# A change to a kernel

A Trainium2 kernel in raw Bass. Each change is traced through the code before it is run; then its result is given, and at the end why.

## The inputs

From the reference program:

~~~python
D_MODEL = 1024
BATCH = 1
SEQ = 512
DEPTH = 2
DEC_BATCH = 8
DEC_SEQ = 8
PAST_LEN = 2048
PAGE_SIZE = 128
N_MIXERS = 2
N_CONV = (DEPTH + 1) // 2
N_ATTN = DEPTH // 2
E_CONV = D_MODEL
CONV_WIDTH = 31
HEAD_DIM = 64
N_HEADS = D_MODEL // HEAD_DIM
E_ATTN = N_HEADS * HEAD_DIM
GROUPS = ((128, 1), (512, 4), (2048, 16))
N_GROUPS = len(GROUPS)
MAX_DIL = 16
Q_BLOCK = 128
ALPHA = (2.0 * DEPTH) ** 0.25
BETA = (8.0 * DEPTH) ** -0.25
LN_EPS = 1e-5
NEG_INF = -1e30
kernel_name = "gated_conformer_conv_dilated_swa_deepnorm_step"
_drawn_inputs = setup_inputs
def setup_inputs(seed: int = 0) -> dict:
    key = jax.random.key(seed)
    ks = jax.random.split(key, 20)
    f32 = jnp.float32
    nrm = lambda k, s: jax.random.normal(k, s, f32)
    kv_shape = lambda w: (N_ATTN, DEC_BATCH, min(w, PAST_LEN), 2, N_HEADS, HEAD_DIM)
    return {
        "x_prompt": nrm(ks[0], (BATCH, SEQ, D_MODEL)),
        "x_sample": nrm(ks[1], (DEC_BATCH, DEC_SEQ, D_MODEL)),
        "cache_kv_w128_d1": nrm(ks[2], kv_shape(GROUPS[0][0])),
        "cache_kv_w512_d4": nrm(ks[3], kv_shape(GROUPS[1][0])),
        "cache_kv_w2048_d16": nrm(ks[4], kv_shape(GROUPS[2][0])),
        "state_conv": 0.5 * nrm(ks[5], (N_CONV, DEC_BATCH, CONV_WIDTH - 1, E_CONV)),
        "conv_w_in": nrm(ks[6], (N_CONV, D_MODEL, 3 * E_CONV)) * D_MODEL ** -0.5,
        "conv_dw_w": nrm(ks[7], (N_CONV, CONV_WIDTH, E_CONV)) * CONV_WIDTH ** -0.5,
        "conv_dw_b": 0.02 * nrm(ks[8], (N_CONV, E_CONV)),
        "conv_ln_g": 1.0 + 0.02 * nrm(ks[9], (N_CONV, E_CONV)),
        "conv_ln_b": 0.02 * nrm(ks[10], (N_CONV, E_CONV)),
        "conv_w_out": nrm(ks[11], (N_CONV, E_CONV, D_MODEL)) * (E_CONV ** -0.5 * BETA),
        "attn_w_in": nrm(ks[12], (N_ATTN, D_MODEL, (3 * N_GROUPS + 1) * E_ATTN)) * D_MODEL ** -0.5,
        "attn_w_out": nrm(ks[13], (N_ATTN, E_ATTN, D_MODEL)) * (E_ATTN ** -0.5 * BETA),
        "norm_g": 1.0 + 0.02 * nrm(ks[14], (DEPTH, D_MODEL)),
        "norm_b": 0.02 * nrm(ks[15], (DEPTH, D_MODEL)),
    }
def setup_inputs(seed=0):
    import zlib
    import numpy as np
    out = dict(_drawn_inputs(seed))
    spreads = {}
    factors = {'conv_dw_b': 8.0, 'conv_ln_g': 8.0, 'conv_ln_b': 8.0}
    for name, (base, spread) in spreads.items():
        noise = np.random.default_rng([zlib.crc32(name.encode()), seed]).standard_normal(out[name].shape)
        drawn = base * np.exp(spread * noise) if base else spread * noise
        out[name] = __import__('jax').numpy.asarray(drawn.astype(out[name].dtype))
    for name, factor in factors.items():
        out[name] = (out[name] * factor).astype(out[name].dtype)
    return out
~~~

## The kernel

This version passes the check below. Parts that the changes do not touch are left out, as marked.

~~~python
from contextlib import ExitStack
import concourse.bass as bass
from concourse import mybir
import numpy as np
F32 = mybir.dt.float32
F32R = mybir.dt.float32r
ALU = mybir.AluOpType
ACT = mybir.ActivationFunctionType
P = 128
D = 1024
KC = D // P
SEQ = 512
NB = 8
NQ = 8
NS = NB * NQ
NT = NS + SEQ
NCL = 4
W = 31
HALO = W - 1
HD = 64
# ... lines 21 to 23 left out
HG = 4
TILES = 1 + 4 + 8
GROUP_OF = [0] + [1] * 4 + [2] * 8
FIRST_OF = (0, 1, 5)
# ... lines 28 to 36 left out
N_OUT0 = U_IN0
# ... lines 38 to 56 left out
SPLIT = NS + 2 * P
# ... lines 58 to 61 left out
IB = P // NCL
BW = 4 * P
KEY_AT = (P, 0, 0, 0)
HELD = 4
# ... lines 66 to 76 left out
END_Z = (6, 7, 0, 1, 2, 3)
# ... lines 78 to 82 left out
Z_AT = [CONV_UNITS.index(("z", j)) for j in range(KC)]
END_AT = Z_AT[END_Z[0]]
# ... lines 85 to 87 left out
AHEAD = 2
SLOTS = 6
VALUE_TAP = 10
def build(nc, d, o):
    with ExitStack() as ctx:
        def sb(name, shape, dt=F32, where=ctx):
            return where.enter_context(nc.sbuf_tensor(name, shape, dt))
        def sem(name):
            return ctx.enter_context(nc.semaphore(name))
        act_hi = sb("act_hi", [P, KC, NT], F32R)
        act_lo = sb("act_lo", [P, KC, NT], F32R)
        with ExitStack() as whole:
            res = sb("res", [P, KC, NT], where=whole)
# ... lines 101 to 105 left out
        ones = sb("ones", [P, P])
# ... lines 107 to 112 left out
        with ExitStack() as lay0:
            with ExitStack() as early:
                u_in = sb("u_in", [P, KC, UW], where=early)
                prod = sb("prod", [P, NS, W], where=early)
                bands = sb("bands", [P, 2, NCL, PACKS, IB], where=early)
                tap_rep = sb("tap_rep", [P, NCL, VR], where=early)
                odd_sum = sb("odd_sum", [P, 2, SEQ], where=early)
                ident32 = sb("ident32", [P, IB], where=early)
            mid_hi = sb("mid_hi", [P, KC, NT], F32R, where=lay0)
            mid_lo = sb("mid_lo", [P, KC, NT], F32R, where=lay0)
            neg_mean = sb("neg_mean", [P, NT], where=lay0)
            std = sb("std", [P, NT], where=lay0)
            rstd = sb("rstd", [P, NT], where=lay0)
            beyond = sb("beyond", [P, 1120], where=lay0)
            with ExitStack() as copied_u:
                u_rep = sb("u_rep", [P, NCL, UR], where=copied_u)
            zs = sb("zs", [P, KC, NT], where=lay0)
            sg = sb("sg", [P, 2, NT], where=lay0)
            sq = sb("sq", [P, 2, NT], where=lay0)
# ... lines 132 to 137 stand in the diff
            ys = sb("ys", [P, KC, NS], where=tail)
            ys_sq = sb("ys_sq", [P, KC, NS], where=tail)
            neg_mean1 = sb("neg_mean1", [P, SEQ], where=tail)
            std1 = sb("std1", [P, SEQ], where=tail)
            rstd1 = sb("rstd1", [P, SEQ], where=tail)
            sq1 = sb("sq1", [P, 2, SEQ], where=tail)
            x_all = sb("x_all", [P, SEQ], where=tail)
            y_norm = sb("y_norm", [P, 5, NS], where=tail)
        with ExitStack() as lay1:
            qT = sb("qT", [P, NG, SEQ], where=lay1)
# ... lines 148 to 150 left out
            zT = sb("zT", [P, SEQ], where=lay1)
            probs = sb("probs", [P, HELD, BW], where=lay1)
            probsT = sb("probsT", [P, 2, 4, NCL, NCL, IB], where=lay1)
# ... lines 154 to 171 left out
        pair = [ctx.enter_context(nc.psum_tensor(f"pair{x}", [P, 1024], F32)) for x in "ABCD"]
        A, B, C, DD = pair
# ... lines 174 to 194 left out
        conv = sem("conv")
        conv_done = sem("conv_done")
        conv_ready = sem("conv_ready")
        prod_done = sem("prod_done")
        sconv = sem("sconv")
        conv_shift_sum = sem("conv_shift_sum")
        conv_shift_ready = sem("conv_shift_ready")
        conv_sq = sem("conv_sq")
# ... lines 203 to 208 stand in the diff
        conv_cent = sem("conv_cent")
        conv_scaled = sem("conv_scaled")
        conv_act = sem("conv_act")
        gated = sem("gated")
        mid_hi_done = sem("mid_hi_done")
        mid_split = sem("mid_split")
        out_part = sem("out_part")
        out_done = sem("out_done")
# ... lines 217 to 313 left out
        def _(sp):
# ... lines 315 to 328 left out
            def store_u(j):
                sp.wait_ge(u_done, 2 * j + 2)
                sp.wait_ge(state_in, 16)
                sp.dma_start(o["conv_p"][:, j, :], u_in[:, j, SEQ:SEQ + HALO]).then_inc(u_stored, 16)
                sp.dma_start(o["conv_s"][:, j, :], u_in[:, j, US + NQ * NB:UW]).then_inc(u_stored, 16)
            def load_x(h):
                sp.dma_start(res[:, 2 * h:2 * h + 2, :], d["xT"][:, 2 * h:2 * h + 2, :]).then_inc(x_in[h], 16)
# ... lines 336 to 342 left out
            def load_masks():
                for c in range(NCL):
                    rows = slice(c * IB, (c + 1) * IB)
                    near = d["mask_p"][IB:2 * IB, c, 0:NCL * P].rearrange("p (c i) -> p c i", c=NCL)
                    for back in range(2):
                        sp.dma_start(mask_p[rows, back, :].rearrange("p (c i) -> p c i", c=NCL),
                                     near[:, :, back * IB:(back + 1) * IB]).then_inc(consts_in[2], 16)
# ... lines 350 to 452 left out
        def _(pe):
            def unit(n, s, src_hi, src_lo):
                pe.wait_ge(w_split, LAND + n + 1)
                for k in range(KC):
                    for q, (w, x) in enumerate(((w_hi, src_hi), (w_hi, src_lo), (w_lo, src_hi))):
                        first, last = k == 0 and q == 0, k == KC - 1 and q == 2
                        lhs = w[:, s, k * P:(k + 1) * P]
                        pe.matmul(tok(s, 0, SPLIT), lhs, x[:, k, 0:SPLIT], start=first, stop=last)
                        mm = pe.matmul(tok(s, SPLIT, NT), lhs, x[:, k, SPLIT:NT], start=first, stop=last)
                mm.then_inc(proj_done, 1)
            def product(out, p, k, q, hi, lo_):
                w = (hi_of(p), hi_of(p), lo_of(p))[q]
                x = (hi, lo_, hi)[q]
                first, last = k == 0 and q == 0, k == KC - 1 and q == 2
                lhs = w[:, k * P:(k + 1) * P]
                pe.matmul(tok(out, 0, SPLIT), lhs, x[:, k, 0:SPLIT], start=first, stop=last)
                return pe.matmul(tok(out, SPLIT, NT), lhs, x[:, k, SPLIT:NT], start=first, stop=last)
            def released(p):
# ... lines 471 to 473 left out
                elif kind == "value":
                    pe.wait_ge(u_done, 2 * j + 2)
                elif j in MIDS:
# ... lines 477 to 479 left out
            def conv_unit(p):
# ... lines 481 to 483 left out
                for k in range(KC):
                    if p == 0:
                        pe.wait_ge(x_split, k + 1)
                    for q in range(3):
                        mm = product(p % 2, p, k, q, act_hi, act_lo)
                mm.then_inc(proj_done, 1)
            def conv_taps(j):
                pe.wait_ge(bands_done, j + 1)
                pe.wait_ge(rep_in, 16 * NCL * (j + 1))
                if j:
                    pe.wait_ge(conv_done, j)
                for m in range(PACKS):
                    for g in range(NCL):
# ... lines 497 to 517 stand in the diff
                if j == 2:
                    pe.wait_ge(conv_done, 1)
                    pe.wait_ge(sconv, 2)
                    pe.matmul(C[:, 0:SEQ], ones[:, :], res[:, 0, NS:NT], start=True, stop=True)
                    pe.matmul(DD[:, 512:512 + NS], ones[:, :], res[:, 0, 0:NS], start=True, stop=True)\
                        .then_inc(conv_shift_sum, 1)
# ... lines 524 to 543 stand in the diff
            for k in range(KC):
                pe.wait_ge(mid_split, k + 1)
                for m in (2, 3, 0, 1) if k < KC - 1 else range(4):
                    if k == 0 and m < 2:
                        pe.wait_ge(silu_done, KC - 1 + m)
                    for q in range(3):
                        mm = product(m, N_OUT0 + m, k, q, mid_hi, mid_lo)
                    if k == KC - 1:
                        mm.then_inc(proj_done, 1)
            def out_sum_of(x, of, first, last):
                pe.matmul(tok(x, 0, SPLIT), ones[:, :], of[:, 0:SPLIT], start=first, stop=last)
                return pe.matmul(tok(x, SPLIT, NT), ones[:, :], of[:, SPLIT:NT], start=first, stop=last)
            for m in range(4, KC):
                pe.wait_ge(w_split, LAND + N_OUT0 + m + 1)
                pe.wait_ge(out_part, m - 3 if m < 6 else m - 1)
                for k in range(KC):
                    for q in range(3):
                        mm = product(m % 2, N_OUT0 + m, k, q, mid_hi, mid_lo)
                mm.then_inc(proj_done, 1)
                if m == 4:
                    pe.wait_ge(out_done, 1)
                    pe.wait_ge(out_part, 3)
                    out_sum_of(2, res[:, 0, :], True, True).then_inc(shift_sum, 1)
# ... lines 567 to 572 left out
            out_sum_of(2, res[:, KC - 1, :], False, True).then_inc(out_sum, 1)
            for k in (KC - 2, KC - 1):
                pe.wait_ge(out_sq, k + 1)
                mm = out_sum_of(3, sq[:, k % 2, :], False, k == KC - 1)
            mm.then_inc(out_sqsum, 1)
# ... lines 578 to 581 left out
            for ks in (*((k,) for k in range(KC - 2)), (KC - 2, KC - 1)):
                pe.wait_ge(y_split, ks[-1] + 1)
                for m in range(4):
                    for k in ks:
                        for q in range(3):
                            mm = product(m, N_IN1 + m, k, q, act_hi, act_lo)
                    if ks[-1] == KC - 1:
                        mm.then_inc(proj_done, 1)
            for i in (1, 3, 4, 5):
                pe.wait_ge(consts_in[i], 16)
            def tile_ready(hg, t):
                T = hg * TILES_HG + t
                pe.wait_ge(tile_in[T % RING], (T // RING + 1) * 16)
            def score_rows(t, S, cols, first, last, keys):
                for ch in range(2):
                    for b in range(4):
                        mm = pe.matmul(S[32 * b:32 * b + 32, cols],
# ... lines 599 to 601 left out
            def key_tiles(hg, bh, lo_, hi_):
                last = hg == HG - 1
                S = (A, C)[bh] if last else pair[2 + bh]
# ... lines 605 to 622 left out
            def turn_rows(hg, bh, T):
# ... lines 624 to 626 left out
                for g in range(NG):
                    mm = pe.transpose(T[0:NS, 512 + g * P:512 + (g + 1) * P],
                                      s_probs[:, bh, NG * P + g * NS:NG * P + (g + 1) * NS], ident[:, :])
                mm.then_inc(spt_done, 1)
            def value_tiles(hg, bh, lo_, hi_):
                last = hg == HG - 1
# ... lines 633 to 637 left out
                for t in range(lo_, hi_):
# ... lines 639 to 642 left out
                    for b in range(4):
                        mm = pe.matmul(C[32 * b:32 * b + 32, at:at + 2 * P], p_col[:, t, 32 * b:32 * b + 32],
                                       ring[:, (hg * TILES_HG + tt) % RING, b * 2 * P:(b + 1) * 2 * P],
                                       start=t == 0, stop=t == TILES - 1)
                    mm.then_inc(tile_used, 1)
# ... lines 648 to 651 left out
            def rows_to_columns(hg, bh):
# ... lines 653 to 656 left out
                for ch in range(2):
                    mm = pe.matmul(C[:, at + ch * 4 * NQ:at + (ch + 1) * 4 * NQ], o_own(bh)[:, ch * P:(ch + 1) * P],
                                   pick[:, :], start=True, stop=True)
                mm.then_inc(sot_done, 1)
            def turn_probs(chunk, b):
                for h in range(2):
                    u = 2 * b + h
                    T = turned_bank(b, h)
# ... lines 665 to 667 left out
                    for at in range(KEY_AT[b], BW, P):
                        mm = pe.transpose(T[:, at:at + P], probs[:, u % HELD, at:at + P], ident[:, :])
                    mm.then_inc(pt_done, 1)
# ... lines 671 to 677 left out
            def mix_classes(chunk):
                for g in range(1, NG):
                    for c in range(NCL):
                        for h in range(2):
                            mm = pe.matmul(DD[HD * h:HD * h + HD, c * P:(c + 1) * P], v_nat[:, g, c, HD * h:HD * h + HD],
                                           probsT[:, h, 1 + g, c, :, :].rearrange("p b i -> p (b i)"),
                                           start=False, stop=g == NG - 1 and c == NCL - 1, skip_group_check=True)
                mm.then_inc(o_done, 1)
# ... lines 686 to 692 left out
            def group(hg, first):
# ... lines 694 to 699 left out
                def scores(ch, b):
                    chunk = hg * 2 + ch
                    S = [score_bank(ch, b, h) for h in range(2)]
# ... lines 703 to 719 left out
                    for g in range(1, NG):
                        for c in range(NCL):
                            at = NS + c * P
                            for h in range(2):
                                mm = pe.matmul(S[h][c * IB:(c + 1) * IB, (1 + g) * P:(2 + g) * P],
# ... lines 725 to 794 left out
            def prompt_half(m, half):
# ... lines 796 to 800 left out
                for k in range(half * KC // 2, (half + 1) * KC // 2):
                    if m == 0:
                        pe.wait_ge(mid1_split[k % 2], k // 2 + 1)
                    for q, (w, x) in enumerate(((w_hi, mid1_hi[:, k, :]), (w_hi, mid1_lo(k)), (w_lo, mid1_hi[:, k, :]))):
                        mm = pe.matmul(unit_bank(m), w[:, s, k * P:(k + 1) * P], x,
                                       start=k == 0 and q == 0, stop=k == KC - 1 and q == 2)
                if half:
                    mm.then_inc(proj_done, 1)
            def sample_unit(m, ks):
                for k in ks:
# ... lines 811 to 814 left out
                    mm = pe.matmul(DD[:, m * NS:(m + 1) * NS], w, res[:, k, 0:NS], start=m == 0 and k == 0,
# ... lines 816 to 842 left out
            pe.matmul(DD[:, 512:512 + SEQ], ones[:, :], x_all[:, :], start=True, stop=True).then_inc(ln_sum, 1)
            for m in range(LAND + 1, KC):
                mm = sample_unit(m, (KC - 2, KC - 1))
            mm.then_inc(proj_done, 1)
            for k in range(KC):
                pe.wait_ge(ln_sq, k + 1)
                pe.matmul(A[:, 0:SEQ], ones[:, :], sq1[:, k % 2, :], start=k == 0, stop=k == KC - 1).then_inc(ln_sqsum, 1)
            pe.wait_ge(sample_out, 4)
            pe.matmul(A[:, 512:512 + NS], ones[:, :], y_norm[:, 0, :], start=True, stop=True).then_inc(ln_sum, 1)
            pe.wait_ge(sample_out, 8)
            pe.matmul(A[:, 512 + NS:512 + 2 * NS], ones[:, :], y_norm[:, 2, :], start=True, stop=True).then_inc(ln_sqsum, 1)
        @block.scalar
        def _(act):
            def split_hi(base, it, per, m):
# ... lines 857 to 860 left out
                act.activation(w_hi[:, m % 2, :], landing[:, m % LAND, :], ACT.Copy).then_inc(hi_done, 1)
            def hi0(p):
                act.wait_ge(w_landed[p % LAND], (p // LAND + 1) * 16)
                if p >= SLOTS:
                    act.wait_ge(proj_done, p - SLOTS + 1)
                act.activation(hi_of(p), landing[:, p % LAND, :], ACT.Copy).then_inc(hi_done, 1)
            hi0(0)
            for k in range(KC):
                if k % 2 == 0:
                    act.wait_ge(x_in[k // 2], 16)
                act.activation(act_hi[:, k, :], res[:, k, :], ACT.Copy).then_inc(x_hi, 1)
                if k == 3:
                    hi0(1)
            act.wait_ge(consts_in[0], 16)
            act.wait_ge(consts_in[1], 16)
            def sample_products(j, lo_, hi_):
                if lo_ == 0:
                    act.wait_ge(u_done, 2 * j + 2)
                    if j:
                        act.wait_ge(sconv, 2 * j - 1)
                    else:
                        act.wait_ge(state_in, 16)
                for w in range(lo_, hi_):
                    act.activation(prod[:, :, w], u_in[:, j, US + w * NB:US + w * NB + NS], ACT.Copy,
                                   scale=vec[:, j, w:w + 1]).then_inc(prod_done, 1)
            def conv_square(j):
                if j < 2:
                    act.wait_ge(conv_ready, j + 1)
# ... lines 889 to 895 stand in the diff
                act.activation(zs[:, j, :], tok(Z_AT[j] % 2), ACT.Copy).then_inc(z_done, 1)
            def load_table(func):
                act.activation(warm[:, :], vec[:, 0, V_EPS:V_EPS + 1], func)
            def z_silu(j):
                act.wait_ge(proj_done, Z_AT[j] + 1)
                act.activation(zs[:, j, :], tok(Z_AT[j] % 2), ACT.Silu).then_inc(silu_done, 1)
            for j in range(KC):
                hi0(GATE_AT[j] + AHEAD)
# ... lines 904 to 907 left out
                hi0(VALUE_AT[j] + AHEAD)
                if j == 2:
                    act.wait_ge(conv_shift_sum, 1)
                    act.activation(shift[:, NS:NT], C[:, 0:SEQ], ACT.Copy, scale=-1.0 / P).then_inc(conv_shift_ready, 1)
                    act.activation(shift[:, 0:NS], DD[:, 512:512 + NS], ACT.Copy, scale=-1.0 / P)\
                        .then_inc(conv_shift_ready, 1)
                elif j == 3:
                    conv_square(0)
                    conv_square(1)
                elif j > 3:
# ... lines 918 to 920 left out
                if j in MID_Z:
                    hi0(Z_AT[MID_Z[j]] + AHEAD)
                if j:
                    sample_products(j - 1, 20, W)
                if j in MID_Z:
                    z_out(MID_Z[j])
            load_table(ACT.Silu)
            hi0(END_AT + AHEAD)
            z_silu(END_Z[0])
# ... lines 930 to 937 stand in the diff
            conv_square(KC - 2)
            hi0(N_OUT0)
            hi0(N_OUT0 + 1)
            act.wait_ge(pe_added, KC)
# ... lines 942 to 959 stand in the diff
                    act.wait_ge(conv_scaled, k + 1)
                    if k >= 2:
# ... lines 962 to 967 stand in the diff
                if k > KC - 2:
                    hi0(N_OUT0 + 4 + k - (KC - 1))
            def out_square(m):
                act.wait_ge(out_cent, m + 1)
                if m >= 2:
                    act.wait_ge(sq_added, max(m - 2, 1))
                act.activation(sq[:, m % 2, :], res[:, m, :], ACT.Square).then_inc(out_sq, 1)
            hi0(N_OUT0 + 6)
            hi0(N_OUT0 + 7)
            hi0(N_IN1)
            hi0(N_IN1 + 1)
            act.wait_ge(shift_sum, 1)
            act.activation(shift[:, :], tok(2), ACT.Copy, scale=-1.0 / P).then_inc(shift_ready, 1)
            for m in range(6):
                out_square(m)
            hi0(N_IN1 + 2)
            out_square(6)
            hi0(N_IN1 + 3)
# ... lines 986 to 988 left out
            act.activation(neg_mean[:, :], tok(2), ACT.Copy, scale=-1.0 / D).then_inc(out_mean, 1)
            act.wait_ge(out_var, 2)
            act.activation(std[:, :], std[:, :], ACT.Sqrt, bias=vec[:, 0, V_EPS:V_EPS + 1]).then_inc(out_std, 1)
            for k in range(KC):
                act.wait_ge(out_scaled, k + 1)
                act.activation(act_hi[:, k, :], res[:, k, :], ACT.Identity, bias=vec[:, k, V_B0:V_B0 + 1],
                               scale=vec[:, k, V_G0:V_G0 + 1]).then_inc(y_hi, 1)
                act.activation(res[:, k, :], res[:, k, :], ACT.Identity, bias=vec[:, k, V_B0:V_B0 + 1],
                               scale=vec[:, k, V_G0:V_G0 + 1]).then_inc(y_ready, 1)
                if k in (3, 5):
                    hi0(N_IN1 + 4 + (k - 3) // 2)
            def exp_rows(hg, bh):
                act.wait_ge(ss_max, hg * 2 + bh + 1)
                act.activation(s_probs[:, bh, :], s_probs[:, bh, :], ACT.Exp, scale=-1.0,
                               bias=s_neg_top[:, bh:bh + 1], accum_out=s_total[:, bh:bh + 1]).then_inc(ss_exp, 1)
            def even_out(chunk, b):
                n = KEY_AT[b] // P
                act.wait_ge(pt_done, chunk * 8 + 2 * b + 1)
                act.activation(probsT[:, 0, n:, :, b, :],
                               turned_bank(b, 0)[:, n * P:].rearrange("p (k c i) -> p k c i", c=NCL, i=IB), ACT.Copy)\
                    .then_inc(pt_out[0], 1)
            def group(hg, first):
                for ch in range(2):
# ... lines 1012 to 1020 left out
                    for i in range(U_CH):
# ... lines 1022 to 1040 left out
                        elif kind == "q":
                            act.activation(qT[:, g, :].rearrange("p (b c i) -> p c b i", c=NCL, i=IB),
                                           tok(evac_pair(first, m), NS, NT).rearrange("p (c b i) -> p c b i", c=NCL, i=IB), ACT.Copy).then_inc(qkv_out, 1)
                        elif kind == "k":
                            act.wait_ge(k_stored[g], 16 + 16 * chunk)
                            act.activation(kT[:, g, :], tok(evac_pair(first, m)), ACT.Copy).then_inc(qkv_out, 1)
                        else:
# ... lines 1048 to 1053 left out
                            act.activation(vT[:, g % 2, :], tok(evac_pair(first, m)), ACT.Copy).then_inc(qkv_out, 1)
# ... lines 1055 to 1072 left out
            def mid1_high(k):
                act.activation(mid1_hi[:, k, :], res[:, k, NS:NT], ACT.Copy).then_inc(mid1_hi_done, 1)
# ... lines 1075 to 1090 left out
            act.activation(neg_mean1[:, :], DD[:, 512:512 + SEQ], ACT.Copy, scale=-1.0 / D).then_inc(ln_mean, 1)
# ... lines 1092 to 1097 left out
            act.activation(std1[:, :], A[:, 0:SEQ], ACT.Sqrt, scale=1.0 / D, bias=vec[:, 0, V_EPS:V_EPS + 1])\
                .then_inc(ln_std, 1)
            act.wait_ge(ln_sum, 2)
            act.activation(y_norm[:, 1, :], A[:, 512:512 + NS], ACT.Copy, scale=-1.0 / D).then_inc(sample_out, 1)
# ... lines 1102 to 1104 left out
            act.activation(y_norm[:, 3, :], A[:, 512 + NS:512 + 2 * NS], ACT.Sqrt, scale=1.0 / D,
                           bias=vec[:, 0, V_EPS:V_EPS + 1]).then_inc(sample_out, 1)
            for k in range(KC):
                act.wait_ge(ln_scaled, k + 1)
                act.activation(xs[:, k, :], xs[:, k, :], ACT.Identity, bias=vec[:, k, V_B1:V_B1 + 1],
                               scale=vec[:, k, V_G1:V_G1 + 1]).then_inc(ln_act, 1)
            act.wait_ge(sample_out, 11)
            for k in range(0, KC, 2):
                act.activation(ys[:, k, :], ys[:, k, :], ACT.Identity, bias=vec[:, k, V_B1:V_B1 + 1],
                               scale=vec[:, k, V_G1:V_G1 + 1]).then_inc(sample_out, 1)
        @block.gpsimd
        def _(pool):
            def lo(dst, src, hi):
                return pool.tensor_tensor(dst, src, hi.bitcast(F32), ALU.subtract)
            def split_lo(base, it, per, m):
                pool.wait_ge(hi_done, base + it * per + m + 1)
                lo(w_lo[:, m % 2, :], landing[:, m % LAND, :], w_hi[:, m % 2, :]).then_inc(w_split, 1)
            pool.sem_inc(w_split, LAND)
            pool.sem_inc(tile_used, RING)
            for s in (*k_stored, *v_stored):
# ... lines 1125 to 1130 stand in the diff
                if j >= 2:
                    pool.wait_ge(pe_added, j - 1)
                pool.tensor_tensor(bands[:, j % 2, :, :, :],
                                   tap_rep[:, :, NV * j:NV * j + PE_TAPS:SH].unsqueeze(3).to_broadcast([P, NCL, PACKS, IB]),
                                   ident32[:, :].unsqueeze(1).unsqueeze(1).to_broadcast([P, NCL, PACKS, IB]), ALU.mult)\
                    .then_inc(bands_done, 1)
            split_lo(N_IN1, 0, 0, 4)
            split_lo(N_IN1, 0, 0, 5)
            pool.wait_ge(y_hi, KC)
# ... lines 1140 to 1148 left out
            for k in range(0, KC, 2):
                pool.wait_ge(mid1_hi_done, k + 1)
                lo(mid1_lo(k), res[:, k, NS:NT], mid1_hi[:, k, :]).then_inc(mid1_split[0], 1)
# ... lines 1152 to 1154 left out
        def _(dve):
# ... lines 1156 to 1159 left out
            def lo(dst, src, hi):
                return dve.tensor_tensor(dst, src, hi.bitcast(F32), ALU.subtract)
            def lo0(p):
                dve.wait_ge(hi_done, p + 1)
                lo(lo_of(p), landing[:, p % LAND, :], hi_of(p)).then_inc(w_split, 1)
            def value(j):
# ... lines 1166 to 1168 left out
                dve.tensor_tensor(u_in[:, j, US + HALO * NB:UW], tok(s, 0, NS), sg[:, j % 2, 0:NS], ALU.mult)\
                    .then_inc(u_done, 1)
                dve.tensor_tensor(by_class(u_in[:, j, HALO:US]), of_class(tok(s, NS, NT)), of_class(sg[:, j % 2, NS:NT]),
                                  ALU.mult).then_inc(u_done, 1)
            def taps(j, lo_, hi_):
                if lo_ == 0:
                    dve.wait_ge(u_done, 2 * j + 2)
                for i in range(lo_, hi_):
                    w, q = PE_TAPS + i, j * DVE_TAPS + i
                    x, acc = u_in[:, j, w:w + SEQ], odd_sum[:, j % 2, :] if i % 2 else res[:, j, NS:NT]
                    if i == 1 or (i == 0 and j < 2):
                        dve.tensor_scalar(acc, x, vec[:, j, w:w + 1], None, ALU.mult).then_inc(conv, 1)
# ... lines 1181 to 1183 left out
                    dve.scalar_tensor_tensor(out=acc, in0=x, scalar=vec[:, j, w:w + 1], in1=acc if i else shift[:, NS:NT],
                                             op0=ALU.mult, op1=ALU.add).then_inc(conv, 1)
            def sample_taps(j):
                dve.wait_ge(prod_done, W * (j + 1))
                dve.tensor_reduce(res[:, j, 0:NS], prod[:, :, :], mybir.AxisListType.X, ALU.add).then_inc(sconv, 1)
                dve.wait_ge(sconv, 2 * j + 1)
                if j < 2:
                    dve.tensor_scalar(res[:, j, 0:NS], res[:, j, 0:NS], vec[:, j, V_DWB:V_DWB + 1], None, ALU.add)\
                        .then_inc(sconv, 1)
                else:
                    dve.scalar_tensor_tensor(out=res[:, j, 0:NS], in0=res[:, j, 0:NS], scalar=vec[:, j, V_DWB:V_DWB + 1],
                                             in1=shift[:, 0:NS], op0=ALU.add, op1=ALU.add).then_inc(sconv, 1)
            def merge(j):
                acc = res[:, j, NS:NT]
# ... lines 1198 to 1202 left out
                dve.tensor_tensor(acc, acc, C[:, 512:512 + SEQ], ALU.add).then_inc(conv_done, 1)
            lo0(0)
            for k in range(KC):
                dve.wait_ge(x_hi, k + 1)
                lo(act_lo[:, k, :], res[:, k, :], act_hi[:, k, :]).then_inc(x_split, 1)
                if k == 3:
                    lo0(1)
# ... lines 1210 to 1215 left out
            lo0(2)
            value(0)
            lo0(3)
            for j in range(KC):
                nxt = list(range(VALUE_AT[j] + 1, (VALUE_AT[j + 1] if j < KC - 1 else END_AT + 3) + 1))
                lo0(nxt[0] + AHEAD)
                taps(j, 0, 6)
                lo0(nxt[1] + AHEAD)
# ... lines 1224 to 1226 left out
                for p in nxt[2:]:
                    lo0(p + AHEAD)
                taps(j, VALUE_TAP, DVE_TAPS)
                sample_taps(j)
                merge(j)
                if j == 1:
                    dve.wait_ge(conv_shift_ready, 2)
                    for k in range(2):
# ... lines 1235 to 1250 stand in the diff
                dve.wait_ge(conv_cent, k + 1)
                dve.tensor_tensor(res[:, k, :], res[:, k, :], rstd[:, :], ALU.mult).then_inc(conv_scaled, 1)
            def gate(k):
                dve.wait_ge(conv_act, k + 1)
                dve.wait_ge(silu_done, SILU_AT[k])
                dve.tensor_tensor(res[:, k, 0:NS], sg[:, k % 2, 0:NS], zs[:, k, 0:NS], ALU.mult).then_inc(gated, 1)
                dve.tensor_tensor(of_class(res[:, k, NS:NT]), by_class(sg[:, k % 2, NS:NT]), of_class(zs[:, k, NS:NT]),
                                  ALU.mult).then_inc(gated, 1)
            def gate_low(k):
                dve.wait_ge(mid_hi_done, k + 1)
                lo(mid_lo[:, k, :], res[:, k, :], mid_hi[:, k, :]).then_inc(mid_split, 1)
            conv_center(0)
            lo0(N_OUT0 + 3)
            dve.wait_ge(conv_std, 1)
            dve.reciprocal(rstd[:, :], std[:, :]).then_inc(conv_rstd, 1)
# ... lines 1266 to 1277 left out
            def residual(m):
                dve.wait_ge(proj_done, N_OUT0 + m + 1)
                dve.scalar_tensor_tensor(out=res[:, m, :], in0=act_hi[:, m, :].bitcast(F32), scalar=ALPHA,
                                         in1=tok(m if m < 4 else m % 2), op0=ALU.mult, op1=ALU.add).then_inc(out_part, 1)
                dve.wait_ge(out_part, m + 1)
                dve.scalar_tensor_tensor(out=res[:, m, :], in0=act_lo[:, m, :].bitcast(F32), scalar=ALPHA, in1=res[:, m, :],
                                         op0=ALU.mult, op1=ALU.add).then_inc(out_done, 1)
            def shift_chunk(m):
                dve.wait_ge(out_done, m + 1)
                dve.tensor_tensor(res[:, m, :], res[:, m, :], shift[:, :], ALU.add).then_inc(out_cent, 1)
            def add_chunk(m):
# ... lines 1289 to 1291 left out
                dve.tensor_tensor(sg[:, 0, :], sg[:, 0, :] if m > 1 else res[:, 0, :], res[:, m, :], ALU.add)                    .then_inc(sum_added, 1)
            def add_square(m):
# ... lines 1294 to 1296 left out
                dve.tensor_tensor(sg[:, 1, :], sg[:, 1, :] if m > 1 else sq[:, 0, :], sq[:, m % 2, :], ALU.add)                    .then_inc(sq_added, 1)
# ... lines 1298 to 1331 left out
            def take_mean(k):
                dve.tensor_tensor(res[:, k, :], res[:, k, :], neg_mean[:, :], ALU.add).then_inc(off_mean, 1)
            def out_scale(k):
                dve.wait_ge(off_mean, k + 1)
                dve.tensor_tensor(res[:, k, :], res[:, k, :], rstd[:, :], ALU.mult).then_inc(out_scaled, 1)
            dve.wait_ge(out_mean, 1)
            dve.tensor_tensor(rstd[:, :], neg_mean[:, :], neg_mean[:, :], ALU.mult).then_inc(out_var, 1)
# ... lines 1339 to 1341 left out
            dve.scalar_tensor_tensor(out=std[:, :], in0=tok(3), scalar=1.0 / D, in1=rstd[:, :],
                                     op0=ALU.mult, op1=ALU.subtract).then_inc(out_var, 1)
            take_mean(1)
            dve.wait_ge(out_std, 1)
            dve.reciprocal(rstd[:, :], std[:, :]).then_inc(out_rstd, 1)
            dve.wait_ge(out_rstd, 1)
            out_scale(0)
            for k in range(KC):
# ... lines 1350 to 1355 left out
                lo(act_lo[:, k, :], res[:, k, :], act_hi[:, k, :]).then_inc(y_split, 1)
# ... lines 1357 to 1359 left out
            def q_fill(hg, bh, g):
# ... lines 1361 to 1364 left out
                for ch in range(2):
                    for half in range(2):
# ... lines 1367 to 1369 left out
                        last = dve.tensor_copy(to((0, TILES, TILES + 1)[g]), src)
                        tiles = (0, 4, 8)[g]
                        for r in range(tiles):
                            last = dve.tensor_copy(to(FIRST_OF[g] + r)[:, :, r::tiles], src[:, :, r::tiles])
                last.then_inc(q_rows, 1)
            def largest_rows(hg, bh):
                S = (A, C)[bh] if hg == HG - 1 else pair[2 + bh]
# ... lines 1377 to 1387 left out
            def p_fill(hg, bh, T, g):
# ... lines 1389 to 1393 left out
                if g == 0:
                    dve.tensor_copy(p_new(bh).rearrange("p g m -> p (g m)"), T[0:NS, 512:512 + NG * P])\
                        .then_inc(p_cols, 1)
                    last = dve.tensor_copy(p_col[:, 0, :], T[:, 0:P])
                tiles = (0, 4, 8)[g]
                for r in range(tiles):
                    last = dve.tensor_copy(rows(p_col[:, FIRST_OF[g] + r, :])[:, :, r::tiles],
# ... lines 1401 to 1631 left out
def kernel(**inputs):
# ... lines 1633 to 1646 left out
    chunks = lambda a: np.ascontiguousarray(a.reshape(a.shape[0], KC, P).transpose(2, 1, 0))
# ... lines 1648 to 1687 left out
~~~

## The check

Each version is built for the chip and then run in the instruction-level simulator with its race detector on. The run must end, and the outputs must be finite and agree with the reference within bounds. A version can fail by a data race, a semaphore race, a deadlock, NaN or inf, wrong values, a read of memory that it has not written, or a refusal by the build. The simulator fills memory that was never written with NaN and refuses most reads of bytes that still belong to an earlier tile.

## Change 1, to the kernel above

~~~diff
--- before.py
+++ after.py
@@ -132,6 +132,7 @@
             shift = sb("shift", [P, NT], where=lay0)
             w_hi_more = sb("w_hi_more", [P, SLOTS - 2, KC * P], F32R, where=lay0)
             w_lo_more = sb("w_lo_more", [P, SLOTS - 2, KC * P], F32R, where=lay0)
+            parts = sb("parts", [P, 2], where=lay0)
         with ExitStack() as tail:
             mid1_hi = sb("mid1_hi", [P, KC, SEQ], F32R, where=tail)
             xs = sb("xs", [P, KC, SEQ], where=tail)
@@ -203,6 +204,10 @@
         conv_sum = sem("conv_sum")
         conv_sqsum = sem("conv_sqsum")
         conv_mean = sem("conv_mean")
+        parts_made = sem("parts_made")
+        sums_out = sem("sums_out")
+        sq_sums_out = sem("sq_sums_out")
+        conv_sqmean = sem("conv_sqmean")
         conv_var = sem("conv_var")
         conv_std = sem("conv_std")
         conv_rstd = sem("conv_rstd")
@@ -497,21 +502,30 @@
                         mm = pe.matmul(C[g * IB:(g + 1) * IB, 512:512 + SEQ], bands[:, j % 2, g, m, :],
                                        u_rep[:, g, SH * m:SH * m + SEQ], start=m == 0, stop=m == PACKS - 1)
                 mm.then_inc(pe_added, 1)
-            def conv_sums(j):
-                first, last = j == 0, j == KC - 1
-                if j < 2:
-                    pe.wait_ge(conv_ready, j + 1)
+            def conv_sums(pair_):
+                first, last = pair_ == 0, pair_ == KC // 2 - 1
+                chunks = (2 * pair_, 2 * pair_ + 1)
+                if first:
+                    pe.wait_ge(conv_ready, 2)
                 else:
-                    pe.wait_ge(conv_done, j + 1)
-                    pe.wait_ge(sconv, 2 * j + 2)
-                pe.matmul(C[:, 0:SEQ], ones[:, :], res[:, j, NS:NT], start=first, stop=last)
-                mm = pe.matmul(DD[:, 512:512 + NS], ones[:, :], res[:, j, 0:NS], start=first, stop=last)
-                if last:
-                    mm.then_inc(conv_sum, 1)
-                pe.wait_ge(conv_sq, j + 1)
-                pe.matmul(DD[:, 0:SEQ], ones[:, :], sq[:, j % 2, NS:NT], start=first, stop=last)
-                pe.matmul(DD[:, 512 + NS:512 + 2 * NS], ones[:, :], sq[:, j % 2, 0:NS], start=False, stop=last,
-                          skip_group_check=True).then_inc(conv_sqsum, 1)
+                    pe.wait_ge(conv_done, 2 * pair_ + 2)
+                    pe.wait_ge(sconv, 4 * pair_ + 4)
+                pe.wait_ge(conv_sq, 2 * pair_ + 2)
+                streams = [x for j in chunks for x in (res[:, j, :], sq[:, j % 2, :])]
+                for t, x in enumerate(streams):
+                    pe.matmul(C[t * IB:(t + 1) * IB, 0:SEQ], ones[:, 0:IB], x[:, NS:NT], start=first, stop=last)
+                for t, x in enumerate(streams):
+                    mm = pe.matmul(DD[t * IB:(t + 1) * IB, 512:512 + NS], ones[:, 0:IB], x[:, 0:NS], start=first, stop=last)
+                mm.then_inc(conv_sqsum, 1)
+            def conv_moments():
+                pe.wait_ge(sums_out, 2)
+                pe.matmul(DD[:, 0:SEQ], ones[:, :], std[:, NS:NT], start=True, stop=True)
+                pe.matmul(C[:, 512:512 + NS], ones[:, :], std[:, 0:NS], start=True, stop=True)\
+                    .then_inc(conv_sum, 1)
+                pe.wait_ge(sq_sums_out, 2)
+                pe.matmul(C[:, 0:SEQ], ones[:, :], shift[:, NS:NT], start=True, stop=True)
+                pe.matmul(DD[:, 512 + 2 * NS:512 + 3 * NS], ones[:, :], shift[:, 0:NS], start=True, stop=True)\
+                    .then_inc(conv_sqmean, 1)
             pe.wait_ge(made, 6)
             for j in range(KC):
                 conv_unit(GATE_AT[j])
@@ -524,20 +538,17 @@
                 conv_unit(VALUE_AT[j])
                 if j:
                     conv_taps(j - 1)
-                if j == 3:
-                    conv_sums(0)
-                    conv_sums(1)
-                elif j > 3:
-                    conv_sums(j - 2)
+                if j in (3, 5, 7):
+                    conv_sums((j - 3) // 2)
                 if j in MID_Z:
                     conv_unit(Z_AT[MID_Z[j]])
             for i, k in enumerate(END_Z):
                 conv_unit(Z_AT[k])
                 if i == 1:
                     conv_taps(KC - 1)
-                    conv_sums(KC - 2)
                 elif i == 3:
-                    conv_sums(KC - 1)
+                    conv_sums(KC // 2 - 1)
+                    conv_moments()
             for m in range(4):
                 pe.wait_ge(w_split, LAND + N_OUT0 + m + 1)
             pe.wait_ge(conv_var, 3)
@@ -889,7 +900,7 @@
                 else:
                     act.wait_ge(conv_done, j + 1)
                     act.wait_ge(sconv, 2 * j + 2)
-                    act.wait_ge(conv_sqsum, j - 1)
+                    act.wait_ge(conv_sqsum, j // 2)
                 act.activation(sq[:, j % 2, :], res[:, j, :], ACT.Square).then_inc(conv_sq, 1)
             def z_out(j):
                 act.wait_ge(proj_done, Z_AT[j] + 1)
@@ -930,8 +941,8 @@
             act.wait_ge(z_done, len(MIDS))
             for k in MIDS:
                 act.activation(zs[:, k, :], zs[:, k, :], ACT.Silu).then_inc(silu_done, 1)
+            hi0(END_AT + AHEAD + 1)
             sample_products(KC - 1, 0, W)
-            hi0(END_AT + AHEAD + 1)
             z_silu(END_Z[1])
             hi0(END_AT + AHEAD + 2)
             hi0(END_AT + AHEAD + 3)
@@ -942,18 +953,20 @@
             z_silu(END_Z[2])
             conv_square(KC - 1)
             z_silu(END_Z[3])
+            act.wait_ge(conv_sqsum, KC // 2)
+            act.wait_ge(parts_made, 5)
+            act.activation(std[:, NS:NT], C[:, 0:SEQ], ACT.Copy, scale=parts[:, 0:1]).then_inc(sums_out, 1)
+            act.activation(std[:, 0:NS], DD[:, 512:512 + NS], ACT.Copy, scale=parts[:, 0:1]).then_inc(sums_out, 1)
             hi0(N_OUT0 + 2)
             act.wait_ge(conv_sum, 1)
-            act.activation(neg_mean[:, NS:NT], C[:, 0:SEQ], ACT.Copy, scale=-1.0 / D).then_inc(conv_mean, 1)
+            act.activation(neg_mean[:, NS:NT], DD[:, 0:SEQ], ACT.Copy).then_inc(conv_mean, 1)
             load_table(ACT.Sqrt)
-            act.wait_ge(conv_sqsum, KC)
-            act.activation(neg_mean[:, 0:NS], DD[:, 512:512 + NS], ACT.Copy, scale=-1.0 / D).then_inc(conv_mean, 1)
+            act.activation(neg_mean[:, 0:NS], C[:, 512:512 + NS], ACT.Copy).then_inc(conv_mean, 1)
             hi0(N_OUT0 + 3)
             act.wait_ge(conv_var, 3)
             act.activation(std[:, :], std[:, :], ACT.Sqrt, bias=vec[:, 0, V_EPS:V_EPS + 1]).then_inc(conv_std, 1)
             load_table(ACT.Silu)
             z_silu(END_Z[4])
-            z_silu(END_Z[5])
             act.wait_ge(u_stored, 16 * 2 * KC)
             for k in range(KC + 1):
                 if k < KC:
@@ -962,6 +975,8 @@
                         act.wait_ge(gated, 2 * (k - 1))
                     act.activation(sg[:, k % 2, :], res[:, k, :], ACT.Silu, bias=vec[:, k, V_LNB:V_LNB + 1],
                                    scale=vec[:, k, V_LNG:V_LNG + 1]).then_inc(conv_act, 1)
+                if k == 1:
+                    z_silu(END_Z[5])
                 if k:
                     act.wait_ge(gated, 2 * k)
                     act.activation(mid_hi[:, k - 1, :], res[:, k - 1, :], ACT.Copy).then_inc(mid_hi_done, 1)
@@ -1125,6 +1140,11 @@
                 pool.sem_inc(s, 16)
             pool.memset(ones[:, :], 1.0).then_inc(made, 1)
             pool.memset(u_in[:, :, 0:HALO], 0.0).then_inc(made, 5)
+            pool.memset(parts[:, :], 0.0).then_inc(parts_made, 1)
+            for t in range(4):
+                pool.wait_ge(parts_made, t + 1)
+                pool.memset(parts[t * IB:t * IB + 1, t % 2:t % 2 + 1], (-1.0 / D, 1.0 / D)[t % 2]).then_inc(parts_made, 1)
+            pool.wait_ge(parts_made, 5)
             pool.wait_ge(ident32_done, 1)
             pool.wait_ge(taps_in, 16 * NCL)
             for j in range(KC):
@@ -1235,16 +1255,21 @@
                         dve.wait_ge(conv_done, k + 1)
                         dve.wait_ge(sconv, 2 * k + 2)
                         dve.tensor_tensor(res[:, k, :], res[:, k, :], shift[:, :], ALU.add).then_inc(conv_ready, 1)
-            for m in range(3):
+            for m in range(2):
                 lo0(N_OUT0 + m)
+            dve.wait_ge(parts_made, 5)
+            dve.wait_ge(sums_out, 1)
+            dve.tensor_scalar(shift[:, NS:NT], C[:, 0:SEQ], parts[:, 1:2], None, ALU.mult).then_inc(sq_sums_out, 1)
+            dve.wait_ge(sums_out, 2)
+            dve.tensor_scalar(shift[:, 0:NS], DD[:, 512:512 + NS], parts[:, 1:2], None, ALU.mult).then_inc(sq_sums_out, 1)
+            lo0(N_OUT0 + 2)
             dve.wait_ge(conv_mean, 2)
             dve.tensor_tensor(rstd[:, :], neg_mean[:, :], neg_mean[:, :], ALU.mult).then_inc(conv_var, 1)
             dve.wait_ge(conv_var, 1)
-            dve.wait_ge(conv_sqsum, KC)
-            dve.scalar_tensor_tensor(out=std[:, NS:NT], in0=DD[:, 0:SEQ], scalar=1.0 / D, in1=rstd[:, NS:NT],
-                                     op0=ALU.mult, op1=ALU.subtract).then_inc(conv_var, 1)
-            dve.scalar_tensor_tensor(out=std[:, 0:NS], in0=DD[:, 512 + NS:512 + 2 * NS], scalar=1.0 / D, in1=rstd[:, 0:NS],
-                                     op0=ALU.mult, op1=ALU.subtract).then_inc(conv_var, 1)
+            dve.wait_ge(conv_sqmean, 1)
+            dve.tensor_tensor(std[:, NS:NT], C[:, 0:SEQ], rstd[:, NS:NT], ALU.subtract).then_inc(conv_var, 1)
+            dve.tensor_tensor(std[:, 0:NS], DD[:, 512 + 2 * NS:512 + 3 * NS], rstd[:, 0:NS], ALU.subtract)\
+                .then_inc(conv_var, 1)
             def conv_center(k):
                 dve.tensor_tensor(res[:, k, :], res[:, k, :], neg_mean[:, :], ALU.add).then_inc(conv_cent, 1)
             def conv_scale(k):
~~~

### Trace

1. Hunks in order.
- `parts` [P,2] F32, 8 bytes per partition, at the end of `lay0`.
- Four new semaphores: `parts_made`, `sums_out`, `sq_sums_out`, `conv_sqmean`.
- `conv_sums` now takes a pair of chunks, with four 32-column streams into C[:,0:512] and DD[:,512:576]. `conv_moments` is new and writes DD[:,0:512], C[:,512:576], C[:,0:512], DD[:,640:704].
- Calls at j = 3, 5, 7, and at END i == 3.
- `conv_square` waits for `j // 2`.
- ACT swaps `hi0(END_AT+AHEAD+1)` with `sample_products`, evacuates sums into `std`, takes `neg_mean` from new banks, and delays `z_silu(END_Z[5])` to k == 1.
- Pool fills `parts`.
- DVE writes scaled sums into `shift`, moves `lo0(N_OUT0+2)`, and forms the variance from C and DD.

2. Arithmetic of `parts`. Pool zeroes it, then writes for t=0..3 at partitions 0, 32, 64, 96: column 0 gets -1/D at 0 and 64, column 1 gets 1/D at 32 and 96. Streams are `res[2p], sq[0], res[2p+1], sq[1]`, so quadrants 0 and 2 hold sums, 1 and 3 squares. `ones[:, 0:IB]` makes all 32 rows of a quadrant equal, and one row of each is kept. Multiplying by column 0 and summing over 128 partitions with `ones` gives -(even + odd)/D = -mean; column 1 gives the mean square. The later `ACT.Copy` without scale and the `ALU.subtract` without 1/D match. Other rows are finite times 0.

3. Pool order: each memset waits for `parts_made >= t+1`, with values 1 to 4, so overlapping writes are ordered; the total is 5. ACT and DVE both wait for 5. Start partitions are multiples of 32.

4. Accumulation flags. Does `start=first` of one stream clear another? The Trainium skill's PSUM page limits the clearing to one bank times the written quadrants; each stream owns its quadrant. For C it is bank 0, while `conv_taps` uses 512:1024, bank 1. For DD it is bank 1. The j == 2 shift sums used the same C and DD regions; ACT reads them and increments `conv_shift_ready`, DVE waits for 2 before `conv_ready`, and pair 0 waits for `conv_ready` 2. Closed. An output at `g * IB` with M=32 already occurs in `conv_taps`, with the same interleaving.

5. `sq` slots. Squares 0,1 have no `conv_sqsum` wait; 2,3 wait for `conv_sqsum` 1; 4,5 for 2; 6,7 for 3. Pair p waits for `conv_sq` 2p+2 and increments after its last read. Pair 1 runs at PE j=5 and waits for `conv_sq` 4, `conv_done` 4, `sconv` 8; the earlier code waited for square 3 at that same point. Pair 2 at j=7 waits for square 5, whose own wait is 2, met by pair 1. `conv_square(6)` waits for pair 2, issued in j=7, before the END units. The call lines 918 to 920 are left out, but the earlier `conv_sums(j - 2)` needed the same squares at the same j. No cycle shows.

6. END section. PE: unit i=3, pair 3 (wait `conv_sq` 8), then moments, then units i=4, 5. Before `sums_out` ACT needs proj_done only up to i=3 (`z_silu(END_Z[3])`), and square 7, which precedes that. hi0(N_OUT0+1) needs, with N_OUT0 = END_AT+6 and SLOTS=6, proj_done of END_AT+2. None needs i=4 or 5. Before `sq_sums_out` DVE runs `lo0(N_OUT0)` and `lo0(N_OUT0+1)`, whose hi0 calls stand before `act.wait_ge(pe_added, KC)`. Then `lo0(N_OUT0+2)` waits for a hi0 that ACT issues after both sums; that needs proj_done END_AT+3, already issued. hi0(N_OUT0+3) needs END_AT+4, the i=3 unit. Units 4 and 5 have their lo0 in the loop (up to END_AT+3+2). No deadlock found.

7. Banks in the moments. ACT reads C0 (sums_out 1), then DD1 (2). DVE reads C0 only after 1 and DD1 only after 2, so the two engines never share a bank. PE waits for sums_out 2, then writes DD0 and C1 while DVE may read C0 and DD1: distinct. C1's last reader is `merge(7)`; pair 3 waited for `conv_done` 8. PE waits for sq_sums_out 2 before writing C0 and DD1, while ACT reads DD0 and C1 after `conv_sum`: distinct. DVE's variance waits for `conv_sqmean`, the last increment; the skill's TensorE page says matmuls complete in program order. PE reaches C and DD again only after `conv_var` 3, and `conv_mean` 2 stands before that.

8. `std` aliases. It stands after `mid_hi`, `mid_lo` and `neg_mean` (39168 bytes into `lay0`), where `bands`, `tap_rep` or perhaps `odd_sum` lay. ACT now writes it earlier than DVE did. Are those readers ordered? ACT waits for `conv_sqsum` 4; PE reaches it after all taps (bands read), which waited for `bands_done` 8 (tap_rep and ident32 read by Pool), and after `conv_done` 8 (odd_sum). Ordered. DVE rewrites `std` after `conv_sqmean`, posted after PE's reads of it. ACT's Sqrt waits for `conv_var` 3.

9. `shift` is overwritten by DVE. Its readers are DVE's own taps, `sample_taps` and `conv_ready` adds, all covered transitively by `conv_done` 8 and `sconv` 16 behind sums_out. PE reads it before `conv_sqmean`; ACT's later write follows `shift_sum` from PE. Closed.

10. Moved `z_silu(END_Z[5])`. ACT at k=1 needs `conv_scaled` 2 and proj_done of the last z unit, neither dependent on silu 8. PE's wait `silu_done >= KC - 1 + m` for m=1 needs 8, which comes before ACT's `gated` wait at k=1. The first MID split needs gate 0, whose z chunk 0 was done earlier. Chunk 3's silu is eighth; `gate(3)` runs later. The SILU_AT table is left out, but the order of silu increments is unchanged. Silu stays the loaded table.

11. Operands. `ACT.Copy` with a [P,1] scale exists in `sample_products`; DVE `tensor_scalar` takes one PSUM input and an SBUF scalar; the subtracts take one PSUM and one SBUF input. PE reads SBUF F32 only. The hi0 swap keeps the p order. `conv_sqsum`'s old waits for KC are both removed in the diff. The 8-byte growth is small; unseen neighbours at the end of the layout cannot be judged.

12. Forecast: no fault follows from the printed lines. The riskiest new access is PE rewriting C bank 0 and DD bank 1 in `conv_moments`, closed by `pe.wait_ge(sq_sums_out, 2)` on top of `pe.wait_ge(sums_out, 2)`. The version should pass.

Verdict before the run: it passes the check (chance of passing: 86 in 100).

### Result

The version passed the check. It also gave the right result on a Trainium2 chip.

## Why change 1 passed

A near version failed with a data race:

~~~text
PsumBankConflict: PSUM bank conflict (core 0): PE WRITE(pairD) and the earlier DVE READ(pairD) both use PSUM bank 7, partitions 0-31, and nothing orders them: the earlier instruction is DVE instruction #207 and engine PE is only synchronized with DVE instructions through #203.
[cut]
~~~

From that version to this one:

~~~diff
--- before.py
+++ after.py
@@ -521,5 +521,5 @@
                 pe.wait_ge(sums_out, 2)
                 pe.matmul(DD[:, 0:SEQ], ones[:, :], std[:, NS:NT], start=True, stop=True)
-                pe.matmul(DD[:, 512 + NS:512 + 2 * NS], ones[:, :], std[:, 0:NS], start=True, stop=True)\
+                pe.matmul(C[:, 512:512 + NS], ones[:, :], std[:, 0:NS], start=True, stop=True)\
                     .then_inc(conv_sum, 1)
                 pe.wait_ge(sq_sums_out, 2)
@@ -961,6 +961,6 @@
             act.wait_ge(conv_sum, 1)
             act.activation(neg_mean[:, NS:NT], DD[:, 0:SEQ], ACT.Copy).then_inc(conv_mean, 1)
-            act.activation(neg_mean[:, 0:NS], DD[:, 512 + NS:512 + 2 * NS], ACT.Copy).then_inc(conv_mean, 1)
             load_table(ACT.Sqrt)
+            act.activation(neg_mean[:, 0:NS], C[:, 512:512 + NS], ACT.Copy).then_inc(conv_mean, 1)
             hi0(N_OUT0 + 3)
             act.wait_ge(conv_var, 3)
~~~

The place that could break is the short window in which `conv_moments` writes while DVE still evacuates the sums.

PE passes `pe.wait_ge(sums_out, 2)`. DVE uses the same value for `dve.wait_ge(sums_out, 2)` and then reads `DD[:, 512:512 + NS]` into `shift[:, 0:NS]`. Nothing orders those two until `pe.wait_ge(sq_sums_out, 2)`, so PE must keep off that bank until then. Each pair is two 2 KiB banks, so that read is pairD's second bank, bank 7.

In the near version the second matmul wrote `DD[:, 512 + NS:512 + 2 * NS]`: other columns, same bank. The message names it: PE WRITE(pairD) against DVE READ(pairD), bank 7.

This version writes `C[:, 512:512 + NS]`, pairC's second bank. Its last printed reader, `merge(KC - 1)`, is covered because the last pair waited for `conv_done` 8. The later writes to C bank 0 and DD's second bank stand behind `sq_sums_out` 2, and DVE's variance behind `conv_sqmean`.

The rule is from the Trainium skill's PSUM page, guard by bank and quadrant rather than address, and the message applies it. The run on the chip also gave right results.

The trace in hindsight. Step 7 decided it: it followed bank by bank what DVE may still read after `sums_out` 2, and found PE's first two targets, DD0 and C1, distinct from C0 and DD1, with `conv_done` 8 closing C1. That is exactly the near version's failure, avoided.

Step 12 named the later writes as the riskiest; the near version broke one matmul earlier, at a place step 7 had closed.

Steps 5, 6, 8 and 10 leaned partly on left-out lines: 918 to 920, the constants behind `N_OUT0` and the early sizes, and `SILU_AT`. The result settles those doubts for this version, along with the tail of the layout in step 11.

To carry over. When a change reuses PSUM regions for a second round of matmuls, list which banks another engine may still be reading at each PE wait, and compare by bank and quadrant, since disjoint columns of one bank still conflict.
